# A change to a kernel

A Trainium2 kernel in raw Bass. Each change is traced through the code before it is run; then its result is given, and at the end why.

## The inputs

From the reference program:

~~~python
D_MODEL = 1024
BATCH = 1
SEQ = 512
DEPTH = 4
N_MIXERS = 3
N_ATTN_LAYERS = (DEPTH + 2) // 3
N_CONV_LAYERS = (DEPTH + 1) // 3
N_POOL_LAYERS = DEPTH // 3
N_HEADS = 8
HEAD_DIM = D_MODEL // N_HEADS // 2
ROT_DIM = HEAD_DIM // 4
ROPE_THETA = 500000.0
Q_BLOCK = 128
LAMBDA_STD = 0.1
CONV_WIDTH = 31
POOL_WINDOWS = (2, 4, 8, 16)
N_POOL_GROUPS = len(POOL_WINDOWS)
POOL_GROUP = D_MODEL // N_POOL_GROUPS
D_FF = int(math.ceil(8 * D_MODEL / 3 / 256) * 256)
ALPHA = float((2 * DEPTH) ** 0.25)
BETA = float((8 * DEPTH) ** -0.25)
LN_EPS = 1e-5
kernel_name = 'hybrid_diffattn_conformer_pool_deepnorm'
_drawn_inputs = setup_inputs
def setup_inputs(seed: int = 0) -> dict:
    key = jax.random.key(seed)
    ks = jax.random.split(key, 24)
    D = D_MODEL
    f32 = jnp.float32
    nrm = lambda k, shape, s: jax.random.normal(k, shape, f32) * s
    return {
        'x': nrm(ks[0], (BATCH, SEQ, D), 1.0),
        'attn_wqkv': nrm(ks[1], (N_ATTN_LAYERS, D, 3 * D), D ** -0.5),
        'attn_wo': nrm(ks[2], (N_ATTN_LAYERS, D, D), BETA * D ** -0.5),
        'attn_lambda': nrm(ks[3], (N_ATTN_LAYERS, 4, HEAD_DIM), LAMBDA_STD),
        'attn_subln_g': 1.0 + nrm(ks[4], (N_ATTN_LAYERS, 2 * HEAD_DIM), 0.02),
        'conv_pw1_w': nrm(ks[5], (N_CONV_LAYERS, D, 2 * D), D ** -0.5),
        'conv_pw1_b': nrm(ks[6], (N_CONV_LAYERS, 2 * D), 0.02),
        'conv_dw_w': nrm(ks[7], (N_CONV_LAYERS, CONV_WIDTH, D), CONV_WIDTH ** -0.5),
        'conv_dw_b': nrm(ks[8], (N_CONV_LAYERS, D), 0.02),
        'conv_ln_g': 1.0 + nrm(ks[9], (N_CONV_LAYERS, D), 0.02),
        'conv_ln_b': nrm(ks[10], (N_CONV_LAYERS, D), 0.02),
        'conv_pw2_w': nrm(ks[11], (N_CONV_LAYERS, D, D), BETA * D ** -0.5),
        'conv_pw2_b': nrm(ks[12], (N_CONV_LAYERS, D), 0.02),
        'pool_w': nrm(ks[13], (N_POOL_LAYERS, N_POOL_GROUPS, POOL_GROUP, POOL_GROUP), BETA * POOL_GROUP ** -0.5),
        'pool_b': nrm(ks[14], (N_POOL_LAYERS, D), 0.02),
        'pool_scale': 1.0 + nrm(ks[15], (N_POOL_LAYERS, D), 0.1),
        'ffn_w13': nrm(ks[16], (DEPTH, D, 2 * D_FF), D ** -0.5),
        'ffn_w2': nrm(ks[17], (DEPTH, D_FF, D), BETA * D_FF ** -0.5),
        'ln1_g': 1.0 + nrm(ks[18], (DEPTH, D), 0.02),
        'ln1_b': nrm(ks[19], (DEPTH, D), 0.02),
        'ln2_g': 1.0 + nrm(ks[20], (DEPTH, D), 0.02),
        'ln2_b': nrm(ks[21], (DEPTH, D), 0.02),
    }
def setup_inputs(seed=0):
    import zlib
    import numpy as np
    out = dict(_drawn_inputs(seed))
    spreads = {}
    factors = {'attn_lambda': 5.94,
     'attn_subln_g': 22.256,
     'conv_pw1_b': 8.0,
     'conv_dw_b': 8.0,
     'conv_ln_g': 24.937,
     'conv_ln_b': 23.495,
     'conv_pw2_b': 4.548,
     'pool_b': 4.57,
     'pool_scale': 3.584}
    for name, (base, spread) in spreads.items():
        noise = np.random.default_rng([zlib.crc32(name.encode()), seed]).standard_normal(out[name].shape)
        drawn = base * np.exp(spread * noise) if base else spread * noise
        out[name] = __import__('jax').numpy.asarray(drawn.astype(out[name].dtype))
    for name, factor in factors.items():
        out[name] = (out[name] * factor).astype(out[name].dtype)
    return out
~~~

## The kernel

This version passes the check below. Parts that the changes do not touch are left out, as marked.

~~~python
import math
from contextlib import ExitStack
import numpy as np
import concourse.bass as bass
from concourse import mybir
D, SEQ, DEPTH = 1024, 512, 4
P = 128
KD = D // P
TB = SEQ // P
BANK = 512
HEADS, HD = 8, 64
ROT = HD // 4
CONV_W = 31
PAD = CONV_W - 1
WINDOWS = (2, 4, 8, 16)
DFF = int(math.ceil(8 * D / 3 / 256) * 256)
FC = DFF // P
ALPHA = float((2 * DEPTH) ** 0.25)
EPS = 1e-5
RING = 4
LEAD = 2
TAIL = 4
ORDER = (2, 3, 0, 1)
UNIT = 8 * P
IN_ORDER = (0, 1, 2, 3)
PE_TAPS = (8, 8, 9, 9, 9, 9, 9, 9)
DIAGS = 16
MIXER = ("attention", "convolution", "pooling")
UNITS = {"attention": (("v", KD), ("qk", 2 * HEADS), ("wo", KD)),
         "convolution": (("pw1", 2 * KD), ("pw2", KD)),
         "pooling": ()}
def lambda_init(i):
    return 0.8 - 0.6 * math.exp(-0.3 * i)
def tap_starts(stream):
    starts = [0]
    for c in range(stream, KD, 2):
        starts.append(starts[-1] + CONV_W - PE_TAPS[c])
    return starts
def order_of(n):
    around_pooling = n // 2 < DEPTH and (MIXER[n // 2 % 3] == "pooling" and n % 2 == 0
                                         or n % 2 == 1 and n // 2 + 1 < DEPTH and MIXER[(n // 2 + 1) % 3] == "pooling")
    return IN_ORDER if around_pooling else ORDER
def to_pooling(b):
    return b % 2 == 0 and 0 < b < 2 * DEPTH and MIXER[b // 2 % 3] == "pooling"
def turned_before(b):
    return sum(TB for k in range(b) if not to_pooling(k))
def first_units():
    at, n = {}, 0
    for i in range(DEPTH):
        for stage, count in UNITS[MIXER[i % 3]] + (("up", 2 * FC), ("down", FC)):
            at[i, stage] = n
            n += count
    return at, n
AHEAD = 2
AHEAD_STAGES = ("v", "pw1", "up")
def ahead_starts():
    at, _ = first_units()
    return sorted(n for (i, stage), n in at.items() if stage in AHEAD_STAGES)
def ahead_place(u):
    for n, start in enumerate(ahead_starts()):
        if start <= u < start + AHEAD:
            return n, u - start
    return None
def ring_number(u):
    return u - AHEAD * sum(start <= u for start in ahead_starts())
def slot_user_before(u):
    place = ahead_place(u)
    if place:
        return ahead_starts()[place[0] - 1] + place[1] if place[0] else None
    for before in range(u - RING, -1, -1):
        if not ahead_place(before) and ring_number(before) == ring_number(u) - RING:
            return before
    return None
def up_bank(i, stage):
    return 4 if order_of(2 * i + (stage == "up") - 1) == ORDER else 0
def first_half(b):
    return slice(2 * P, SEQ) if order_of(b - 1) == ORDER else slice(0, 2 * P)
def second_half(b):
    return slice(0, 2 * P) if order_of(b - 1) == ORDER else slice(2 * P, SEQ)
def column_layout():
    at, n = {}, 0
    for j in range((DEPTH + 2) // 3):
        at["subln_g", j] = n
        n += 1
    for j in range((DEPTH + 1) // 3):
        for name, count in (("pw1_b", 2 * KD), ("dw_b", KD), ("dw_w", CONV_W * KD)):
            at[name, j] = n
            n += count
    return at, n
C_IDENT, C_MASK, C_COS, C_SIN = 0, P, 2 * P, 2 * P + SEQ
C_ALL = C_SIN + SEQ
GROUPS = len(WINDOWS)
EDGE = max(WINDOWS)
B_FIRST, B_EDGE = GROUPS * P, 2 * GROUPS * P
B_ALL = B_EDGE + GROUPS * EDGE
def build(nc, x, wqkv, wo, lam, pw1, cln_g, cln_b, pw2, pw2_b, pool_w, pool_b, pool_s, w13, w2, g1, b1, g2, b2,
          columns, constants, bands, out):
    f32, f32r, bf16 = mybir.dt.float32, mybir.dt.float32r, mybir.dt.bfloat16
    ALU, ACT, AX = mybir.AluOpType, mybir.ActivationFunctionType, mybir.AxisListType
# ... lines 100 to 102 left out
    def sb(name, shape, dt=f32):
        return ctx.enter_context(nc.sbuf_tensor(name, shape, dt))
    def sem(name):
        return ctx.enter_context(nc.semaphore(name))
# ... lines 107 to 114 left out
    xT_lo = sb("xT_lo", [P, KD, SEQ], f32r)
    hid = sb("hid", [P, FC * SEQ])
    raw = sb("raw", [P, RING, UNIT])
    w_hi = sb("w_hi", [P, RING, UNIT], f32r)
# ... lines 119 to 125 left out
    cst = sb("cst", [P, C_ALL])
    ident = cst[:, C_IDENT:C_IDENT + P]
    ident_b = sb("ident_b", [P, P], bf16)
    mask_b = sb("mask_b", [P, P], bf16)
# ... lines 130 to 135 left out
    var_eps = sb("var_eps", [P, 2])
    rstd = sb("rstd", [P, 2])
    row_sum = sb("row_sum", [P, 2])
    neg_mean = sb("neg_mean", [P, 2])
    sq_sum = sb("sq_sum", [P, 2])
    neg_half = sb("neg_half", [P, TB])
    neg_max = sb("neg_max", [P, 2, 2])
    den = sb("den", [P, 2, 2])
    rden = sb("rden", [P, 2, 2])
    eps_den = sb("eps_den", [P, 2, TB])
    o_sq = sb("o_sq", [P, TB])
    coef = sb("coef", [P, 2])
    o_nat = sb("o_nat", [P, TB, P])
    o_ms = sb("o_ms", [P, TB])
    o_rstd = sb("o_rstd", [P, TB])
    v_nat = hid[:, 0:TB * D].rearrange("p (t n) -> p t n", t=TB)
    oT0 = TB * D
    qk0 = oT0 + KD * SEQ
    qkT = hid[:, qk0:qk0 + 4 * SEQ].rearrange("p (r s n) -> p r s n", r=2, s=2)
    glu = hid[:, 0:KD * (PAD + SEQ)]
    dw0 = KD * (PAD + SEQ)
    diag = prob.rearrange("p a b n -> p (a b n)").rearrange("p (s n) -> p s n", n=P)
    z_nat = hid[:, 0:TB * D].rearrange("p (t n) -> p t n", t=TB)
    cln_g_rows, cln_b_rows = mix_gb[:, 0, :], hid[:, dw0 + KD * SEQ:dw0 + KD * SEQ + D]
    warm = sb("warm", [P, 1])
    pT = hid[:, 0:KD * SEQ].rearrange("p (k n) -> p k n", n=SEQ)
    pool_wt = prob.rearrange("p a b n -> p a (b n)")
    band = diff.rearrange("p a n -> p (a n)")
    band_edge = diffT[:, 0, 0:GROUPS * EDGE]
    ps = ctx.enter_context(nc.psum_tensor("ps", [P, 8, BANK], f32))
    T_BANK, S_BANK = 3, 4
    def o_bank(j):
        return 0 if j == HEADS - 1 else 2
    raw_loaded = [sem(f"raw_loaded{r}") for r in range(RING)]
    x_loaded, col_loaded, cst_loaded, lam_loaded = sem("x_loaded"), sem("col_loaded"), sem("cst_loaded"), sem("lam_loaded")
    ln_loaded, mix_loaded, stored = sem("ln_loaded"), sem("mix_loaded"), sem("stored")
    w_hi_done, w_lo_done, w_used = sem("w_hi_done"), sem("w_lo_done"), sem("w_used")
    a_hi_done, a_lo_done = sem("a_hi_done"), sem("a_lo_done")
    gate_done, gated = sem("gate_done"), sem("gated")
    y_ready, var_ready, rstd_ready, x_new = sem("y_ready"), sem("var_ready"), sem("rstd_ready"), sem("x_new")
    xT_ready, xT_hi_done, xT_lo_done = sem("xT_ready"), sem("xT_hi_done"), sem("xT_lo_done")
# ... lines 177 to 191 left out
    rope_lanes = [(n + half_rot) % ROT if n < ROT else n for n in range(32)]
    diag_done, diag_used = sem("diag_done"), sem("diag_used")
    chain_step = [sem("chain_step0"), sem("chain_step1")]
    conv_ready, cvar_done, crstd_done, ccentred, cnormed, swished, cback, chi_done, clo_done = (
        sem("conv_ready"), sem("cvar_done"), sem("crstd_done"), sem("ccentred"), sem("cnormed"), sem("swished"),
        sem("cback"), sem("chi_done"), sem("clo_done"))
    dve_step = sem("dve_step")
    def gated_before(i, stage):
        n = 0
        for j in range(i):
            n += FC + (KD if MIXER[j % 3] == "convolution" else 0)
        return n + (KD if stage == "up" and MIXER[i % 3] == "convolution" else 0)
    def chunks_before(i, stage):
        n = 0
        for j in range(i + 1):
            if j == i and stage != "down":
                return n
            if MIXER[j % 3] == "attention":
                n += KD
            if j < i:
                n += FC
        return n
    def weight_hi(u):
        place = ahead_place(u)
        return f_hi[:, place[1], :] if place else w_hi[:, ring_number(u) % RING, :]
    def weight_lo(u):
        place = ahead_place(u)
        return f_lo[:, place[1], :] if place else w_lo[:, ring_number(u) % RING, :]
    def loaded(u):
        return 16 * (u // RING + 1)
    def next_unit(i, half):
        if half == 0:
            return unit0[i, "up"]
        first = UNITS[MIXER[(i + 1) % 3]]
        return unit0[i + 1, first[0][0] if first else "up"]
    block = ctx.enter_context(nc.Block())
    @block.sync
    def _(sp):
        def load(u, src, i=None):
            r = u % RING
            step = 0 if i is None else i * RING
            if u >= RING:
                sp.wait_ge(w_hi_done, step + (u - RING + 1))
                sp.wait_ge(w_lo_done, step + (u - RING + 1))
            sp.dma_start(raw[:, r, :] if len(src.shape) == 2 else raw[:, r, :].rearrange("p (k n) -> p k n", n=src.shape[2]),
                         src).then_inc(raw_loaded[r], 16)
        def by_rows(w, c):
            return w[bass.ds(c * P, P), 0:D] if not isinstance(c, int) else w[c * P:(c + 1) * P, 0:D]
        def by_columns(w, c):
            v = w.rearrange("(k p) n -> p k n", p=P)
            return v[:, :, bass.ds(c, P)]
        def load_rows(w, u0, n):
            k = n % RING
            for c in range(k):
                load(u0 + c, by_rows(w, c))
            if n >= RING:
                with sp.Fori(0, n // RING) as i:
                    for c in range(RING):
                        load(u0 + k + c, by_rows(w, i * RING + (k + c)), i)
        def load_pairs(w, u0, n, first, second):
            for c in range(2):
                load(u0 + 2 * c, by_columns(w, first + c * P))
                load(u0 + 2 * c + 1, by_columns(w, second + c * P))
            with sp.Fori(0, n // 2 - 1) as i:
                for c in range(2):
                    for s, start in enumerate((first, second)):
                        load(u0 + RING + 2 * c + s, by_columns(w, i * (2 * P) + (start + (2 + c) * P)), i)
        for t in ORDER:
            sp.dma_start(x_nat[:, t, :], x[t * P:(t + 1) * P, :]).then_inc(x_loaded, 16)
        sp.dma_start(cst[:, :], constants).then_inc(cst_loaded, 16)
# ... lines 262 to 279 left out
    def _(pool):
# ... lines 281 to 287 left out
        for i in range(DEPTH):
            mixer = MIXER[i % 3]
            for half, (g, b) in enumerate(((g1, b1), (g2, b2))):
# ... lines 291 to 324 left out
                if half == 0 and mixer == "convolution":
                    pool.wait_ge(mix_loaded, 16)
                    pool.dma_start(cln_g_rows, cln_g[i // 3:i // 3 + 1, :].to_broadcast([P, D])).then_inc(mix_loaded, 16)
                    pool.dma_start(cln_b_rows, cln_b[i // 3:i // 3 + 1, :].to_broadcast([P, D])).then_inc(mix_loaded, 16)
                    pool.wait_ge(xT_ready, TB * (n + 1))
                    for t in ORDER:
# ... lines 331 to 343 left out
    def _(act):
        def split_w(u, i=None, scale=RING):
            r = u % RING
            step = 0 if i is None else i * scale
            turns = 0 if i is None else i * (16 * (scale // RING))
            act.wait_ge(raw_loaded[r], turns + loaded(u))
            if slot_user_before(u) is not None:
                act.wait_ge(w_used, step + (slot_user_before(u) + 1))
            nc.scalar.activation(weight_hi(u), raw[:, r, :], ACT.Copy).then_inc(w_hi_done, 1)
        def split_a(src, slot):
            nc.scalar.activation(a_hi[:, slot, :], src, ACT.Copy).then_inc(a_hi_done, 1)
        def transposed(b, s):
            t = order_of(b - 1)[s]
            act.wait_ge(xT_ready, TB * b + s + 1)
            src = ps[:, 2 * t:2 * t + 2, :].rearrange("p b (k n) -> p (b k) n", n=P)
            if to_pooling(b):
                nc.scalar.activation(pT[:, :, t * P:(t + 1) * P], src, ACT.Copy).then_inc(pT_done, 1)
            else:
                nc.scalar.activation(xT_hi[:, :, t * P:(t + 1) * P], src, ACT.Copy).then_inc(xT_hi_done, 1)
# ... lines 363 to 366 left out
            def pair(c, it=None):
                for k in range(1 if c == 0 else 0, 2):
                    split_w(u0 + 2 * c + LEAD + k, it)
                step = 0 if it is None else it * RING
                act.wait_ge(w_used, step + (u0 + 2 * c + which + 1))
                if g0 + c >= 2:
                    act.wait_ge(gated, (0 if it is None else it * 2) + (g0 + c - 1))
                kind = dict(bias=bias(c)) if bias else {}
                nc.scalar.activation(gate[:, c % 2, :], ps[:, bank + 2 * (c % 2) + which, :], func, **kind).then_inc(gate_done, 1)
# ... lines 376 to 388 left out
            def chunk(c, it=None):
                arrived(c, it)
                if c >= RING:
                    act.wait_ge(w_used, (0 if it is None else it * RING) + (u0 + c - RING + 1))
                src = hid[:, base + c * SEQ:base + (c + 1) * SEQ] if it is None else \
                    hid[:, bass.ds(it * (RING * SEQ) + (base + c * SEQ), SEQ)]
                split_a(src, c % RING)
# ... lines 396 to 412 left out
            def squares(s):
                t = order_of(b - 1)[s]
                act.wait_ge(mean_ready, TB * (b - 1) + s + 1)
                nc.scalar.activation(ps[:, 2 * t:2 * t + 2, :], x_nat[:, t, :].rearrange("p (b n) -> p b n", b=2), ACT.Square,
                                     bias=neg_mean[:, s % 2:s % 2 + 1], accum_out=sq_sum[:, s % 2:s % 2 + 1]).then_inc(sq_done, 1)
# ... lines 418 to 435 left out
        act.wait_ge(cst_loaded, 16)
        nc.scalar.activation(ident_b[:, :], ident, ACT.Copy).then_inc(setup_act, 1)
        nc.scalar.activation(mask_b[:, :], cst[:, C_MASK:C_MASK + P], ACT.Copy).then_inc(setup_act, 1)
        for s in range(TB):
# ... lines 440 to 445 left out
        for i in range(DEPTH):
            mixer = MIXER[i % 3]
            if mixer == "attention":
# ... lines 449 to 458 left out
                def at(it, n, base):
                    return base if it is None else it * (2 * n) + base
                def exps(j, c, it):
                    k = TB * (H0 + j) + c
                    act.wait_ge(max_done, at(it, TB, k + 1))
                    w = (c + 1) * P
                    for m in range(2):
                        e = nc.scalar.activation(prob[:, c % 2, m, 0:w], ps[:, S_BANK + 2 * (c % 2) + m, 0:w], ACT.Exp,
                                                 bias=neg_max[:, c % 2, m:m + 1], accum_out=den[:, c % 2, m:m + 1])
                    e.then_inc(exp_done, 1)
                def turned(j, c, it):
                    act.wait_ge(diff_turned, at(it, TB, TB * (H0 + j) + c + 1))
                    w = (c + 1) * P
                    nc.scalar.activation(diffT[:, c % 2, 0:w], ps[:, T_BANK, 0:w], ACT.Copy).then_inc(diffT_done, 1)
                def square(j, it):
                    act.wait_ge(pv_done, at(it, TB, TB * (H0 + j + 1)))
                    for c in range(TB):
                        e = nc.scalar.activation(gate[:, 0, c * P:(c + 1) * P], ps[:, o_bank(j), c * P:(c + 1) * P], ACT.Square,
                                                 accum_out=o_sq[:, c:c + 1])
                    e.then_inc(o_squared, 1)
                def out_head(j, it):
                    act.wait_ge(o_turned, at(it, 1, H0 + j + 1))
                    lo = oT0 + j * SEQ
                    dst = hid[:, lo:lo + SEQ] if it is None else hid[:, bass.ds(it * (2 * SEQ) + lo, SEQ)]
                    nc.scalar.activation(dst, ps[:, o_bank(j), :], ACT.Copy, scale=gain[:, i // 3:i // 3 + 1]).then_inc(oT_done, 1)
                def step(j, it=None):
# ... lines 485 to 510 left out
                def chunk(c):
                    act.wait_ge(oT_done, H0 + c + 1)
                    if c >= RING:
                        act.wait_ge(w_used, w0 + c - RING + 1)
                    split_a(hid[:, oT0 + c * SEQ:oT0 + (c + 1) * SEQ], c % RING)
                square(y - 1, None)
                exps(y, 0, None)
# ... lines 518 to 549 left out
            elif mixer == "convolution":
                c0 = col["pw1_b", i // 3] + KD
                tap_at = [col["dw_w", i // 3] + c * CONV_W + k for c in range(KD) for k in range(PE_TAPS[c])]
                def diagonal(n):
                    if n >= DIAGS:
                        act.wait_ge(diag_used, n - DIAGS + 1)
                    nc.scalar.activation(diag[:, n % DIAGS, :], ident, ACT.Copy,
                                         scale=cols[:, tap_at[n]:tap_at[n] + 1]).then_inc(diag_done, 1)
                up(i, "pw1", KD, ACT.Sigmoid, lambda c: cols[:, c0 + c:c0 + c + 1])
                nc.scalar.activation(warm[:, :], neg_half[:, 0:1], ACT.Silu).then_inc(setup_act, 1)
                w0 = unit0[i, "pw2"]
                act.wait_ge(col_loaded, 16)
                for n in range(sum(PE_TAPS)):
                    if n == DIAGS:
                        for c in range(LEAD, RING):
                            split_w(w0 + c)
                    diagonal(n)
                for s, t in enumerate(ORDER):
                    act.wait_ge(cnormed, s + 1)
                    nc.scalar.activation(z_nat[:, t, :], z_nat[:, t, :], ACT.Silu).then_inc(swished, 1)
                    act.wait_ge(cback, s + 1)
                    src = ps[:, 2 * t:2 * t + 2, :].rearrange("p b (k n) -> p (b k) n", n=P)
                    nc.scalar.activation(xT_hi[:, :, t * P:(t + 1) * P], src, ACT.Copy).then_inc(chi_done, 1)
                for c in range(RING, KD):
                    split_w(w0 + c)
                blocks(i, 0)
            else:
                blocks(i, 0)
            up(i, "up", FC, ACT.Silu, None)
            g0 = gated_before(i, "up")
            def arrived(c, it):
                act.wait_ge(gated, (0 if it is None else it * RING) + (g0 + c + 1))
            down(i, "down", FC, 0, arrived)
            blocks(i, 1)
    @block.vector
    def _(dve):
        steps = [0]
        def link(ins, it=None, per=0):
            steps[0] += 1
            ins.then_inc(dve_step, 1)
            dve.wait_ge(dve_step, steps[0] if it is None else it * per + steps[0])
        def split_w(u, it=None):
            r = u % RING
            dve.wait_ge(w_hi_done, (0 if it is None else it * RING) + (u + 1))
            nc.vector.tensor_tensor(weight_lo(u), raw[:, r, :], weight_hi(u).bitcast(f32), ALU.subtract).then_inc(w_lo_done, 1)
        def split_a(src, slot, n):
            dve.wait_ge(a_hi_done, n)
            nc.vector.tensor_tensor(a_lo[:, slot, :], src, a_hi[:, slot, :].bitcast(f32), ALU.subtract).then_inc(a_lo_done, 1)
        def down(i, stage, n, base):
            u0, a0 = unit0[i, stage], chunks_before(i, stage)
            def chunk(c, it=None):
                src = hid[:, base + c * SEQ:base + (c + 1) * SEQ] if it is None else \
                    hid[:, bass.ds(it * (RING * SEQ) + (base + c * SEQ), SEQ)]
                split_a(src, c % RING, (0 if it is None else it * RING) + (a0 + c + 1))
            chunk(0)
# ... lines 605 to 618 left out
        def normalise(i, half, s, last_unit, onward):
# ... lines 620 to 643 left out
            nc.vector.tensor_scalar(var_eps[:, part], sq_sum[:, part], 1.0 / D, EPS, ALU.mult, ALU.add).then_inc(var_ready, 1)
            if s and onward:
                transposed(n + 1, s - 1)
            dve.wait_ge(ln_centred, TB * n + s + 1)
            dve.wait_ge(rstd_ready, TB * n + s + 1)
            nc.vector.scalar_tensor_tensor(xs, centred, rstd[:, part], ln_gb[:, 1, :], ALU.mult, ALU.add).then_inc(x_new, 1)
        def transposed(b, s):
            t = order_of(b - 1)[s]
            dve.wait_ge(xT_hi_done, turned_before(b) + s + 1)
            src = ps[:, 2 * t:2 * t + 2, :].rearrange("p b (k n) -> p (b k) n", n=P)
            at = slice(t * P, (t + 1) * P)
            nc.vector.tensor_tensor(xT_lo[:, :, at], src, xT_hi[:, :, at].bitcast(f32), ALU.subtract).then_inc(xT_lo_done, 1)
        def blocks(i, half, last_unit):
            b = 2 * i + half + 1
            onward = b < 2 * DEPTH and not to_pooling(b)
            from_pooling = b % 2 and MIXER[i % 3] == "pooling"
            def split_ahead():
                for k in range(AHEAD):
                    split_w(next_unit(i, half) + k)
            if onward and not from_pooling:
                split_ahead()
            for s in range(TB):
                if s == TB - 1 and from_pooling:
                    split_ahead()
                normalise(i, half, s, last_unit, onward)
# ... lines 669 to 689 left out
        for i in range(DEPTH):
            mixer = MIXER[i % 3]
            if mixer == "attention":
# ... lines 693 to 695 left out
                PER = 2 * (4 * 2 + 2)
                def at(it, n, base):
                    return base if it is None else it * (2 * n) + base
                def head_max(j, c, it):
                    k = TB * (H0 + j) + c
                    dve.wait_ge(s_ready, at(it, TB, k + 1))
                    src = ps[:, S_BANK + 2 * (c % 2):S_BANK + 2 * (c % 2) + 2, 0:(c + 1) * P]
                    nc.vector.tensor_reduce(neg_max[:, c % 2, :], src, AX.X, ALU.max, negate=True).then_inc(max_done, 1)
                def combine(j, c, it):
                    dve.wait_ge(exp_done, at(it, TB, TB * (H0 + j) + c + 1))
                    par, w = c % 2, (c + 1) * P
                    nc.vector.scalar_tensor_tensor(eps_den[:, j % 2, c:c + 1], den[:, par, 0:1], 2 * HD * EPS, den[:, par, 0:1],
                                                   ALU.mult, ALU.mult)
                    link(nc.vector.reciprocal(rden[:, par, 1:2], den[:, par, 1:2]), it, PER)
                    link(nc.vector.scalar_tensor_tensor(coef[:, par:par + 1], den[:, par, 0:1], rden[:, par, 1:2],
                                                        neg_lam[:, j3:j3 + 1], ALU.mult, ALU.mult), it, PER)
                    nc.vector.scalar_tensor_tensor(diff[:, par, 0:w], prob[:, par, 1, 0:w], coef[:, par:par + 1],
                                                   prob[:, par, 0, 0:w], ALU.mult, ALU.add).then_inc(diff_done, 1)
                def mean_square(j, it):
                    dve.wait_ge(o_squared, at(it, 1, H0 + j + 1))
                    nc.vector.tensor_tensor(o_ms[:, :], o_sq[:, :], eps_den[:, j % 2, :], ALU.add).then_inc(o_ms_done, 1)
                def norm_head(j, it):
                    dve.wait_ge(o_rstd_done, at(it, 1, H0 + j + 1))
                    nc.vector.tensor_tensor(o_nat[:, :, :], ps[:, o_bank(j), :].rearrange("p (t n) -> p t n", t=TB),
                                            o_rstd[:, :].unsqueeze(2).to_broadcast([P, TB, P]), ALU.mult).then_inc(o_normed, 1)
                def rope_first(r, it=None):
                    s, scale = r % 2, HD ** -0.5 if r % 2 == 0 else 1.0
                    dve.wait_ge(w_used, (0 if it is None else it * RING) + (u0 + r + 1))
                    nc.vector.scalar_tensor_tensor(mix_scratch[:, s, :], ps[:, s, :], scale, cst[:, C_COS:C_COS + SEQ],
                                                   ALU.mult, ALU.mult)
                    nc.vector.stream_shuffle(rope_scratch[:, s, :], ps[:, s, :], rope_lanes).then_inc(rope_taken, 1)
                def rope_second(r, it=None):
                    s, par, scale = r % 2, r // 2 % 2, HD ** -0.5 if r % 2 == 0 else 1.0
                    dve.wait_ge(rope_taken, at(it, 2, 2 * H0 + r + 1))
                    link(nc.vector.scalar_tensor_tensor(qkT[:, par, s, :], rope_scratch[:, s, :], scale, cst[:, C_SIN:C_SIN + SEQ],
                                                        ALU.mult, ALU.mult), it, PER)
                    nc.vector.tensor_tensor(qkT[:, par, s, :], qkT[:, par, s, :], mix_scratch[:, s, :], ALU.add).then_inc(roped, 1)
# ... lines 733 to 771 left out
                def chunk(c):
                    split_a(hid[:, oT0 + c * SEQ:oT0 + (c + 1) * SEQ], c % RING, a0 + c + 1)
                head_max(y, 0, None)
                head_max(y, 1, None)
# ... lines 776 to 809 left out
            elif mixer == "convolution":
                u0, g0 = unit0[i, "pw1"], gated_before(i, "pw1")
                padded = glu.rearrange("p (k n) -> p k n", n=PAD + SEQ)
                link(nc.vector.memset(padded[:, :, 0:PAD], 0.0))
                starts = [tap_starts(0), tap_starts(1)]
                dws = [hid[:, dw0 + c * SEQ:dw0 + (c + 1) * SEQ] for c in range(KD)]
                def tap(stream, m):
                    d = max(j for j in range(KD // 2) if starts[stream][j] <= m)
                    c, n = 2 * d + stream, m - starts[stream][d]
                    k = CONV_W - 1 - n
                    at = c * (PAD + SEQ) + k
                    src, w = hid[:, at:at + SEQ], col["dw_w", 0] + c * CONV_W + k
                    if n == 0:
                        b = col["dw_b", 0] + c
                        nc.vector.tensor_scalar(dws[c], src, cols[:, w:w + 1], cols[:, b:b + 1],
                                                ALU.mult, ALU.add).then_inc(chain_step[stream], 1)
                    else:
                        dve.wait_ge(chain_step[stream], m)
                        nc.vector.scalar_tensor_tensor(dws[c], src, cols[:, w:w + 1], dws[c],
                                                       ALU.mult, ALU.add).then_inc(chain_step[stream], 1)
                def glued(c):
                    dve.wait_ge(gate_done, g0 + c + 1)
                    dve.wait_ge(w_used, u0 + 2 * c + 1)
                    b = col["pw1_b", 0] + c
                    at = c * (PAD + SEQ) + PAD
                    nc.vector.scalar_tensor_tensor(hid[:, at:at + SEQ], ps[:, up_bank(i, "pw1") + 2 * (c % 2), :], cols[:, b:b + 1], gate[:, c % 2, :],
                                                   ALU.add, ALU.mult).then_inc(gated, 1)
                ALONE, PACE = 8, 6
                totals = [starts[0][-1], starts[1][-1]]
                x_at, y_at = 0, 0
                for c in range(KD):
                    for k in range(1 if c == 0 else 0, 2):
                        split_w(u0 + 2 * c + LEAD + k)
                    if c == 1:
                        dve.wait_ge(gated, g0 + 1)
                        for m in range(ALONE):
                            tap(0, m)
                        x_at = ALONE
                    if c >= 2:
                        dve.wait_ge(gated, g0 + c)
                        for m in range(PACE):
                            tap(1, y_at + m)
                            tap(0, x_at + m)
                        x_at, y_at = x_at + PACE, y_at + PACE
                    glued(c)
                dve.wait_ge(gated, g0 + KD)
                while y_at < totals[1]:
                    tap(1, y_at)
                    y_at += 1
                    if x_at < totals[0]:
                        tap(0, x_at)
                        x_at += 1
                def centred(s, t):
                    dve.wait_ge(conv_ready, s + 1)
                    for h in range(2):
                        st = nc.vector.bn_stats(stats[:, s % 2, h, :], ps[:, 2 * t + h, :])
                    link(st)
                    link(nc.vector.bn_aggr(mean_var[:, s % 2, :], stats[:, s % 2, :, :].rearrange("p h n -> p (h n)")))
                    nc.vector.tensor_scalar(var_eps[:, s % 2:s % 2 + 1], mean_var[:, s % 2, 1:2], EPS, None, ALU.add).then_inc(cvar_done, 1)
                    if s == 0:
                        dve.wait_ge(mix_loaded, 48)
                    nc.vector.scalar_tensor_tensor(z_nat[:, t, :], ps[:, 2 * t:2 * t + 2, :].rearrange("p b n -> p (b n)"),
                                                   mean_var[:, s % 2, 0:1], cln_g_rows, ALU.subtract, ALU.mult).then_inc(ccentred, 1)
                def scaled(s, t):
                    dve.wait_ge(crstd_done, s + 1)
                    dve.wait_ge(ccentred, s + 1)
                    nc.vector.scalar_tensor_tensor(z_nat[:, t, :], z_nat[:, t, :], rstd[:, s % 2:s % 2 + 1], cln_b_rows,
                                                   ALU.mult, ALU.add).then_inc(cnormed, 1)
                def back_lo(s, t):
                    dve.wait_ge(chi_done, s + 1)
                    src = ps[:, 2 * t:2 * t + 2, :].rearrange("p b (k n) -> p (b k) n", n=P)
                    at = slice(t * P, (t + 1) * P)
                    nc.vector.tensor_tensor(xT_lo[:, :, at], src, xT_hi[:, :, at].bitcast(f32), ALU.subtract).then_inc(clo_done, 1)
                w0 = unit0[i, "pw2"]
                for c in range(LEAD, RING):
                    split_w(w0 + c)
                for s, t in enumerate(ORDER):
                    centred(s, t)
                    if s:
                        back_lo(s - 1, ORDER[s - 1])
                    scaled(s, t)
                back_lo(TB - 1, ORDER[TB - 1])
                for c in range(RING, KD):
                    split_w(w0 + c)
                blocks(i, 0, unit0[i, "pw2"] + KD - 1)
# ... lines 895 to 898 left out
            def pair(c, it=None):
                for k in range(1 if c == 0 else 0, 2):
                    split_w(u0 + 2 * c + LEAD + k, it)
                dve.wait_ge(gate_done, (0 if it is None else it * 2) + (g0 + c + 1))
                dve.wait_ge(w_used, (0 if it is None else it * RING) + (u0 + 2 * c + 2))
                dst = hid[:, c * SEQ:(c + 1) * SEQ] if it is None else hid[:, bass.ds(it * (2 * SEQ) + c * SEQ, SEQ)]
                nc.vector.tensor_tensor(dst, gate[:, c % 2, :], ps[:, bank + 2 * (c % 2) + 1, :], ALU.mult).then_inc(gated, 1)
            pair(0)
# ... lines 907 to 911 left out
            blocks(i, 1, unit0[i, "down"] + FC - 1)
    @block.tensor
    def _(pe):
        def exact(dst, lhs, rhs, start, stop, check=False):
            nc.tensor.matmul(dst, lhs[0], rhs[0], start=start, stop=False, skip_group_check=check)
            nc.tensor.matmul(dst, lhs[0], rhs[1], start=False, stop=False, skip_group_check=check)
            return nc.tensor.matmul(dst, lhs[1], rhs[0], start=False, stop=stop, skip_group_check=check)
        def split_ready(u, it=None):
            step = 0 if it is None else it * RING
            pe.wait_ge(w_hi_done, step + (u + 1))
            pe.wait_ge(w_lo_done, step + (u + 1))
        def up_unit(u, bank, it=None, part=None):
            if part != 1:
                split_ready(u, it)
            ks = range(KD) if part is None else range(part * KD // 2, (part + 1) * KD // 2)
            for k in ks:
                w = [x[:, k * P:(k + 1) * P] for x in (weight_hi(u), weight_lo(u))]
                m = exact(ps[:, bank, :], w, (xT_hi[:, k, :], xT_lo[:, k, :]), k == 0, k == KD - 1)
            if part != 0:
                m.then_inc(w_used, 1)
        def up_columns(u, bank, at):
            split_ready(u)
            for k in range(KD):
                w = [x[:, k * P:(k + 1) * P] for x in (weight_hi(u), weight_lo(u))]
                m = exact(ps[:, bank, at], w, (xT_hi[:, k, at], xT_lo[:, k, at]), k == 0, k == KD - 1)
            return m
# ... lines 938 to 940 left out
            def pair(c, it=None):
                if g0 + c >= 2:
                    pe.wait_ge(gated, (0 if it is None else it * 2) + (g0 + c - 1))
                for s in range(2):
                    up_unit(u0 + 2 * c + s, bank + 2 * (c % 2) + s, it)
# ... lines 946 to 956 left out
        def down_block(acts, u, t, start, stop, half=None):
            lhs = [a[:, t * P:(t + 1) * P] for a in acts]
            for h in range(2):
                m = exact(ps[:, 2 * t + h, :], lhs, [w[:, h * BANK:(h + 1) * BANK] for w in (weight_hi(u), weight_lo(u))], start, stop)
            return m
        def chunk_ready(n, it=None):
            step = 0 if it is None else it * RING
            pe.wait_ge(a_hi_done, step + n)
            pe.wait_ge(a_lo_done, step + n)
        def turn(b, s):
            t = order_of(b - 1)[s]
            if b:
                pe.wait_ge(x_new, TB * (b - 1) + s + 1)
            for k in range(KD):
                m = nc.tensor.transpose(ps[:, 2 * t + k // 4, (k % 4) * P:(k % 4 + 1) * P], x_nat[:, t, k * P:(k + 1) * P], ident)
            m.then_inc(xT_ready, 1)
        def pool_turn(b, t):
# ... lines 974 to 987 left out
        def turned(b):
            pe.wait_ge(xT_hi_done, turned_before(b + 1))
            pe.wait_ge(xT_lo_done, turned_before(b + 1))
        def v_block(u0, c, t):
            return down_block((xT_hi[:, c, :], xT_lo[:, c, :]), u0 + c, t, c == 0, c == KD - 1)
        def ahead(b, k):
            if k == 0:
                pe.wait_ge(xT_hi_done, turned_before(b) + 2)
                pe.wait_ge(xT_lo_done, turned_before(b) + 2)
            i, stage = b // 2, "up" if b % 2 else UNITS[MIXER[b // 2 % 3]][0][0]
            u0 = unit0[i, stage]
            if stage == "v":
                split_ready(u0 + k)
                for t in order_of(b - 1)[:2]:
                    v_block(u0, k, t)
            else:
                up_columns(u0 + k, up_bank(i, stage) + k, first_half(b))
        def turns_end(b):
            ahead(b, 0)
            turn(b, 2)
            ahead(b, 1)
            turn(b, 3)
            ahead(b, 2)
# ... lines 1011 to 1013 left out
            def acts(c):
                return a_hi[:, c % RING, :], a_lo[:, c % RING, :]
            def chunk(c, it=None):
                chunk_ready(a0 + c + 1, it)
                split_ready(u0 + c, it)
                for s, t in enumerate(first_banks):
                    if c == 0 and s == 2:
                        bank_free()
                    m = down_block(acts(c), u0 + c, t, c == 0, False)
                m.then_inc(w_used, 1)
# ... lines 1024 to 1036 left out
            def acts(c):
                return a_hi[:, c % RING, :], a_lo[:, c % RING, :]
# ... lines 1039 to 1064 left out
        for i in range(DEPTH):
            mixer = MIXER[i % 3]
            if mixer == "attention":
# ... lines 1068 to 1082 left out
                def at(it, n, base):
                    return base if it is None else it * (2 * n) + base
                def unit(r, it=None, part=None):
                    if r >= 2 and part != 1:
                        pe.wait_ge(rope_taken, at(it, 2, 2 * H0 + r - 1))
                    up_unit(u0 + r, r % 2, it, part)
# ... lines 1089 to 1105 left out
                def turn_diff(j, c, it):
                    k = TB * (H0 + j) + c
                    pe.wait_ge(diff_done, at(it, TB, k + 1))
                    if k:
                        pe.wait_ge(diffT_done, at(it, TB, k))
                    for kc in range(c + 1):
                        e = nc.tensor.transpose(ps[:, T_BANK, kc * P:(kc + 1) * P], diff[:, c % 2, kc * P:(kc + 1) * P], ident)
                    e.then_inc(diff_turned, 1)
                def values(j, c, it):
                    k = TB * (H0 + j) + c
                    if c == 0 and H0 + j and j < HEADS - 1:
                        pe.wait_ge(oT_done, at(it, 1, H0 + j))
                    pe.wait_ge(diffT_done, at(it, TB, k + 1))
                    for kc in range(c + 1):
                        lo = kc * D + j * P
                        v = hid[:, lo:lo + P] if it is None else hid[:, bass.ds(it * (2 * P) + lo, P)]
                        e = nc.tensor.matmul(ps[:, o_bank(j), c * P:(c + 1) * P], diffT[:, c % 2, kc * P:(kc + 1) * P], v,
                                             start=kc == 0, stop=kc == c)
                    e.then_inc(pv_done, 1)
                def turn_head(j, it):
                    pe.wait_ge(o_normed, at(it, 1, H0 + j + 1))
                    for c in range(TB):
                        e = nc.tensor.transpose(ps[:, o_bank(j), c * P:(c + 1) * P], o_nat[:, c, :], ident)
                    e.then_inc(o_turned, 1)
# ... lines 1130 to 1162 left out
                z = y + 1
                def part(c, t, last=False):
                    chunk_ready(a0 + c + 1)
                    split_ready(w0 + c)
                    m = down_block((a_hi[:, c, :], a_lo[:, c, :]), w0 + c, t, c == 0, False)
                    if last:
                        m.then_inc(w_used, 1)
                scores(y, 0, None)
# ... lines 1171 to 1212 left out
                pe.wait_ge(oT_done, H0 + HEADS)
                part(0, 0, True)
                part(1, 0, True)
                part(2, 0, True)
                part(3, 0)
                part(3, 1)
                part(3, 3, True)
                heads += HEADS
                down_end(i, "wo", KD)
            elif mixer == "convolution":
                u0, g0 = unit0[i, "pw1"], gated_before(i, "pw1")
                up(i, "pw1", KD)
                pe.wait_ge(gated, g0 + KD)
                def conv_out(c, t):
                    return ps[:, 2 * t + c // 4, (c % 4) * P:(c % 4 + 1) * P]
                def chain(c, t):
                    at = dw0 + c * SEQ + t * P
                    return nc.tensor.matmul(conv_out(c, t), hid[:, at:at + P], ident, start=False, stop=c % 4 == 3)
                def chain_ready(c):
                    pe.wait_ge(chain_step[c % 2], tap_starts(c % 2)[c // 2 + 1])
                n = 0
                for c in range(KD):
                    for k in range(PE_TAPS[c]):
                        n += 1
                        pe.wait_ge(diag_done, n)
                        for t in range(TB):
                            at = c * (PAD + SEQ) + k + t * P
                            m = nc.tensor.matmul(conv_out(c, t), hid[:, at:at + P], diag[:, (n - 1) % DIAGS, :],
                                                 start=c % 4 == 0 and k == 0, stop=False)
                        m.then_inc(diag_used, 1)
                for c in range(KD - 2):
                    chain_ready(c)
                    for t in range(TB):
                        chain(c, t)
                for c in range(KD - 2, KD):
                    chain_ready(c)
                for t in ORDER:
                    for c in range(KD - 2, KD):
                        m = chain(c, t)
                    m.then_inc(conv_ready, 1)
                w0, b = unit0[i, "pw2"], 2 * i + 1
                def back(s):
                    t = ORDER[s]
                    pe.wait_ge(swished, s + 1)
                    for c in range(KD):
                        m = nc.tensor.transpose(conv_out(c, t), z_nat[:, t, c * P:(c + 1) * P], ident)
                    m.then_inc(cback, 1)
                def first_units_of(s):
                    t = ORDER[s]
                    pe.wait_ge(chi_done, s + 1)
                    pe.wait_ge(clo_done, s + 1)
                    for c in range(RING):
                        if s == 0:
                            split_ready(w0 + c)
                        m = down_block((xT_hi[:, c, :], xT_lo[:, c, :]), w0 + c, t, c == 0, False)
                        if s == TB - 1:
                            m.then_inc(w_used, 1)
                def later_units(s):
                    t = ORDER[s]
                    for c in range(RING, KD):
                        if s == 0:
                            split_ready(w0 + c)
                        m = down_block((xT_hi[:, c, :], xT_lo[:, c, :]), w0 + c, t, False, c == KD - 1)
                        if s == TB - 1:
                            m.then_inc(w_used, 1)
                    if s < TB - 1:
                        m.then_inc(y_ready, 1)
# ... lines 1280 to 1289 left out
            else:
                b = 2 * i + 1
                def pooled_out(t):
                    pe.wait_ge(pT_done, t + 1)
                    for g in range(GROUPS):
                        half = (g % 2) * 2 * P
                        for part in range(2):
                            m = nc.tensor.matmul(ps[:, 2 * t + g // 2, half:half + 2 * P], pT[:, 2 * g + part, t * P:(t + 1) * P],
                                                 pool_wt[:, part, g * 2 * P:(g + 1) * 2 * P],
                                                 start=g % 2 == 0 and part == 0, stop=g % 2 == 1 and part == 1)
                    m.then_inc(y_ready if t < TB - 1 else pw_done, 1)
                pe.wait_ge(pool_scaled, 2)
# ... lines 1302 to 1327 left out
def pooling_bands():
    c = np.zeros((P, B_ALL), np.float32)
    frm, to = np.arange(P)[:, None], np.arange(P)[None, :]
    for g, w in enumerate(WINDOWS):
        near = (frm <= to) & (frm > to - w)
        c[:, g * P:(g + 1) * P] = near / np.float32(w) - np.eye(P)
        c[:, B_FIRST + g * P:B_FIRST + (g + 1) * P] = near / np.minimum(to + 1, w).astype(np.float32) - np.eye(P)
        c[:, B_EDGE + g * EDGE:B_EDGE + (g + 1) * EDGE] = (frm - P > to[:, :EDGE] - w) / np.float32(w)
    return c
def kernel(**inputs):
# ... lines 1338 to 1340 left out
    at, n = column_layout()
    columns = np.zeros((P, n), np.float32)
    def put(name, j, v):
        v = v.reshape(-1, P).T
        columns[:, at[name, j]:at[name, j] + v.shape[1]] = v
    for j in range(a["attn_subln_g"].shape[0]):
        put("subln_g", j, a["attn_subln_g"][j])
    for j in range(a["conv_pw1_b"].shape[0]):
        put("pw1_b", j, a["conv_pw1_b"][j])
        put("dw_b", j, a["conv_dw_b"][j])
        taps = a["conv_dw_w"][j].reshape(CONV_W, KD, P).transpose(2, 1, 0)
        columns[:, at["dw_w", j]:at["dw_w", j] + CONV_W * KD] = taps.reshape(P, KD * CONV_W)
    send = {
        "x": a["x"][0], "wqkv": a["attn_wqkv"], "wo": a["attn_wo"], "lam": a["attn_lambda"].reshape(-1, 4 * HD),
# ... lines 1355 to 1362 left out
    for name, v in send.items():
        arrays[f"in_{name}"] = np.ascontiguousarray(v)
        aps[name] = nc.dram_tensor(f"in_{name}", v.shape, mybir.dt.from_np(v.dtype), kind="ExternalInput").ap()
    out = nc.dram_tensor("out", (SEQ, D), mybir.dt.float32, kind="ExternalOutput").ap()
# ... lines 1367 to 1370 left out
~~~

## The check

Each version is built for the chip and then run in the instruction-level simulator with its race detector on. The run must end, and the outputs must be finite and agree with the reference within bounds. A version can fail by a data race, a semaphore race, a deadlock, NaN or inf, wrong values, a read of memory that it has not written, or a refusal by the build. The simulator fills memory that was never written with NaN and refuses most reads of bytes that still belong to an earlier tile.

## Change 1, to the kernel above

~~~diff
--- before.py
+++ after.py
@@ -23,7 +23,7 @@
 ORDER = (2, 3, 0, 1)
 UNIT = 8 * P
 IN_ORDER = (0, 1, 2, 3)
-PE_TAPS = (8, 8, 9, 9, 9, 9, 9, 9)
+PE_TAPS = (10, 10, 10, 10, 10, 10, 11, 11)
 DIAGS = 16
 MIXER = ("attention", "convolution", "pooling")
 UNITS = {"attention": (("v", KD), ("qk", 2 * HEADS), ("wo", KD)),
@@ -845,13 +845,16 @@
                         for m in range(ALONE):
                             tap(0, m)
                         x_at = ALONE
+                    if c == KD - 1:
+                        glued(c)
                     if c >= 2:
                         dve.wait_ge(gated, g0 + c)
                         for m in range(PACE):
                             tap(1, y_at + m)
                             tap(0, x_at + m)
                         x_at, y_at = x_at + PACE, y_at + PACE
-                    glued(c)
+                    if c < KD - 1:
+                        glued(c)
                 dve.wait_ge(gated, g0 + KD)
                 while y_at < totals[1]:
                     tap(1, y_at)
@@ -1230,26 +1233,42 @@
                     return nc.tensor.matmul(conv_out(c, t), hid[:, at:at + P], ident, start=False, stop=c % 4 == 3)
                 def chain_ready(c):
                     pe.wait_ge(chain_step[c % 2], tap_starts(c % 2)[c // 2 + 1])
-                n = 0
-                for c in range(KD):
-                    for k in range(PE_TAPS[c]):
-                        n += 1
-                        pe.wait_ge(diag_done, n)
-                        for t in range(TB):
-                            at = c * (PAD + SEQ) + k + t * P
-                            m = nc.tensor.matmul(conv_out(c, t), hid[:, at:at + P], diag[:, (n - 1) % DIAGS, :],
-                                                 start=c % 4 == 0 and k == 0, stop=False)
-                        m.then_inc(diag_used, 1)
+                taps = [(c, k) for c in range(KD) for k in range(PE_TAPS[c])]
+                early = len(taps) - DIAGS
+                def tap(n, t):
+                    c, k = taps[n]
+                    at = c * (PAD + SEQ) + k + t * P
+                    return nc.tensor.matmul(conv_out(c, t), hid[:, at:at + P], diag[:, n % DIAGS, :],
+                                            start=c % 4 == 0 and k == 0, stop=False)
+                def last_taps(t, last=False):
+                    for n in range(early, len(taps)):
+                        if t == ORDER[0]:
+                            pe.wait_ge(diag_done, n + 1)
+                        m = tap(n, t)
+                        if last:
+                            m.then_inc(diag_used, 1)
+                def last_chains(t):
+                    for c in range(KD - 2, KD):
+                        chain_ready(c)
+                        m = chain(c, t)
+                    m.then_inc(conv_ready, 1)
+                for n in range(early):
+                    pe.wait_ge(diag_done, n + 1)
+                    for t in range(TB):
+                        m = tap(n, t)
+                    m.then_inc(diag_used, 1)
                 for c in range(KD - 2):
                     chain_ready(c)
                     for t in range(TB):
                         chain(c, t)
-                for c in range(KD - 2, KD):
-                    chain_ready(c)
-                for t in ORDER:
-                    for c in range(KD - 2, KD):
-                        m = chain(c, t)
-                    m.then_inc(conv_ready, 1)
+                last_taps(ORDER[0])
+                last_taps(ORDER[1])
+                last_chains(ORDER[0])
+                last_taps(ORDER[2])
+                last_chains(ORDER[1])
+                last_taps(ORDER[3], True)
+                last_chains(ORDER[2])
+                last_chains(ORDER[3])
                 w0, b = unit0[i, "pw2"], 2 * i + 1
                 def back(s):
                     t = ORDER[s]
~~~

### Trace

**Step 1. The hunks.**
- `PE_TAPS` becomes (10,10,10,10,10,10,11,11). It feeds `tap_starts`, `tap_at`, the diagonal count, `diag_done`, `diag_used` and `chain_step`.
- The DVE convolution loop issues `glued(7)` ahead of the c = 7 taps. It touches `gated`, `gate`, PSUM, and glu channel 7 in `hid`.
- The PE convolution is reordered. The first `early` taps run as before and chains 0..5 follow. The last 16 taps and chains 6, 7 then run one time block at a time, with `conv_ready` raised between them. It touches `ps` banks 0..7, `hid`, `diag`, `diag_used` and `conv_ready`.

**Step 2. Tap counts.**
The new sum is 6·10 + 2·11 = 82. The DVE share is 31−10 = 21 for channels 0..5 and 20 for channels 6 and 7. `tap_starts(0)` and `tap_starts(1)` are both [0,21,42,63,83].
PE taps run k = 0..PE_TAPS−1, and DVE taps run k = 30 down to 31−21 = 10 (11 for channels 6 and 7). Together they cover 0..30 exactly once. The first DVE tap of each channel still has n = 0 and adds the bias.
`chain_ready(6)` waits for `chain_step[0] >= 83` and `chain_ready(7)` for `chain_step[1] >= 83`. DVE drains both streams to `totals` = 83, so the counts are reachable.

**Step 3. DVE loop by hand.**
- c = 1: stream 0 taps 0..7, x_at = 8.
- c = 2: taps (1, 0..5) and (0, 8..13), leaving x = 14, y = 6.
- c = 4: (1, 12..17) and (0, 20..25). Tap m = 21 starts channel 2, which needs `gated >= g0+3`; the wait is g0+4.
- c = 5: (1, 18..23). Tap m = 21 starts channel 3, which needs g0+4; the wait is g0+5.
- c = 7: `glued(7)` comes first, then the wait for g0+7, then (1, 30..35) on channel 3 and (0, 38..43). Tap m = 42 starts channel 4, which needs g0+5. This leaves x = 44, y = 36.

The final loop takes the rest after `dve.wait_ge(gated, g0 + KD)`. Every source channel has arrived before its taps.

**Step 4. Can the early `glued(7)` deadlock or collide?**
It waits for `gate_done >= g0+8` and `w_used >= u0+15`. ACT's gate 7 waits for `gated >= g0+6`, as does PE's pair 7 (`g0 + c - 1`). Both are met by `glued(5)`, issued two trips earlier. No waited value depends on the moved taps.
It writes `hid` columns from 7·542+30 = 3824 to 4335. The c = 7 taps read channels 3, 2 and 4 and write from `dw0` = 4336 upwards, so they are disjoint.
The wait for g0+7 with increment g0+8 already issued uses increments of one engine only, and the Trainium skill page on PSUM calls the VectorE queue strict FIFO. That closes it.

**Step 5. Does the diagonal ring hold?**
`early` = 82−16 = 66. ACT's last diagonal, n = 81, waits for `diag_used >= 66`. The early loop supplies exactly 66, each on the t = 3 matmul of its tap. Slots for n = 66..81 are 2..15, 0, 1, all distinct, and no later diagonal overwrites them. `last_taps(ORDER[0])` waits for `diag_done` 67..82, and the three later calls follow on the same engine. The last call raises `diag_used` by 16, to 82. The ring holds.

**Step 6. Accumulation flags.**
`start` is true at (c=0,k=0) and (c=4,k=0). Those are n = 0 and n = 40, both early, once per t. Late taps are c = 6, k = 6..10 (n = 66..70) and c = 7, k = 0..10 (n = 71..81). They go to bank 2t+1 with `start=False`. Channel 7's columns have cleared bits, so its first tap overwrites them and the rest accumulate. `chain(3,t)` closes bank 2t, and `chain(7,t)` closes bank 2t+1 after all its taps. Sums are complete for each t when `last_chains(t)` runs.

**Step 7. PSUM banks against DVE.**
The PE order is: late taps t=2, late taps t=3, chains t=2 (`conv_ready` 1), late taps t=0, chains t=3 (`conv_ready` 2), late taps t=1, chains t=0, chains t=1.
After `conv_ready` 1, DVE reads banks 4 and 5 while PE writes banks 1 and 7. After 2, DVE reads banks 6 and 7 while PE writes banks 3 and 1. These are separate banks.

**Step 8. SBUF against DVE: what else does `conv_ready` release?**
Apart from its own `dve_step` links, `centred(s, t)` waits only for `conv_ready, s + 1` (and `mix_loaded` at s = 0). It then writes `z_nat[:, t, :]`, where `z_nat = hid[:, 0:TB * D]`. That aliases `glu = hid[:, 0:KD * (PAD + SEQ)]`, which is 0..4335. In the old order every tap matmul preceded the first `conv_ready`. Now some taps come after it.
Late taps read channel 6 (3252..3793) and channel 7 (3794..4335).
- s = 0, t = 2: DVE writes 2048..3071. Late taps for t = 0 and t = 1 start at 3252 or above, so nothing overlaps.
- s = 1, t = 3: DVE writes 3072..4095 once `conv_ready >= 2`. PE issues `last_taps(ORDER[3], True)`, t = 1, after the matmul that raises it to 2. For c = 6, k = 6 it reads from 3252+6+128 = 3386 to 3513. For c = 7, k = 0 it reads 3922..4049, and for k = 10 it reads 3932..4059. All lie inside 3072..4095.

**Step 9. Does anything else order that pair?**
Ahead of the s = 1 write, DVE waits on `conv_ready` 2, its own `dve_step` links, and `crstd_done` and `ccentred` from s = 0. `crstd_done` comes from the s = 0 variance. None of these comes from PE work later than `chain(7,3)`.
`diag_used` does reach 82 after those reads, but DVE has no wait on it in this path. On the PE side, `last_taps` for t = 1 waits for nothing. The reads and the write are on independent engines with no semaphore between them, which the architecture page names as a real hazard. If the write lands first, the taps for t = 1 read centred values.

**Step 10. Remaining places.**
- s = 2, t = 0: writes 0..1023 after `conv_ready` 3. Its chains follow all the taps, and chains read only from 4336 up, so it is clean.
- s = 3: also after every tap.
- The ACT `Silu` on `z_nat[:, 2, :]` touches 2048..3071 only.
- `back(0)` follows all the chains on PE.

**Step 11. Weighing.**
Counts, flags, banks and the ring close, and no deadlock was found. One fault stands: the write of `z_nat[:, 3, :]` is unordered with PE's late reads of glu channels 6 and 7 for t = 1. It needs no unseen line and exists on every schedule as a missing order. Wrong values would follow only on some timings. The forecast is that the race detector reports a data race in `hid`.

Verdict before the run: it fails with a data race (chance of passing: 4 in 100).

### Result

The version failed with a data race.

~~~text
RaceCondition: Single-core race (core 0)
WRITE(hid) without proper synchronization with prior op READ(hid) which is PE instruction #3637, but this WRITE is only synchronized with PE instructions through #3636.
Prior Instruction I-8446 :  PE Matmult out=[dt.float32@ps_set+1792:[[4096, 128], [1, 128]]] in=[dt.float32@prob_set+256:[[2048, 128], [1, 128]], dt.float32@hid_set+3386:[[11264, 128], [1, 128]]] start_tensor_calc=False stop_tensor_calc=False tile_size=(128, 128) tile_position=(0, 0)  update:S[diag_used]++1
Current Instruction I-4200 : DVE TensorScalarPtr out=[dt.float32@hid_set+3072:[[11264, 128], [1, 1024]]] in=[dt.float32@ps_set+3072:[[4096, 128], [1, 1024]], dt.float32@mean_var_set+2:[[4, 128], [1, 1]], dt.float32@mix_gb_set:[[2048, 128], [1, 1024]]] op0=AluOpType.subtract reverse0=False op1=AluOpType.mult reverse1=False apply_transpose=False is_tensor_scalar_addr=False is_scalar_tensor_tensor=True is_tensor_tensor_scan=False negate_second_output=False  update:S[ccentred]++1
~~~

## Trying a fix

Steps 8 and 9 found this. PE #3637 reads `hid` from 3386 for tap 66 at t = 1; the DVE write from 3072 is ordered only through #3636. The write needs `diag_used` at `sum(PE_TAPS)`, 82; waiting there keeps PE's new order.

~~~diff
--- before.py
+++ after.py
@@ -872,4 +872,6 @@
                     if s == 0:
                         dve.wait_ge(mix_loaded, 48)
+                    if s == 1:
+                        dve.wait_ge(diag_used, sum(PE_TAPS))
                     nc.vector.scalar_tensor_tensor(z_nat[:, t, :], ps[:, 2 * t:2 * t + 2, :].rearrange("p b n -> p (b n)"),
                                                    mean_var[:, s % 2, 0:1], cln_g_rows, ALU.subtract, ALU.mult).then_inc(ccentred, 1)
~~~

The 82nd `diag_used` increment sits on the last tap at t = 1, so the s = 1 write follows every late read. `MIXER` and `DEPTH` give one convolution layer, so 82 is the final count. Before it PE waits for nothing that `centred(1)` supplies, so no deadlock appears. The s = 0 write ends at 3071, below channel 6. What remains is an unseen consumer, such as the load of `pool_wt` over `diag`, that relied on the old order. Chance of passing: 88 in 100.

The patched version passed the check.

The run confirms that the added wait orders the s = 1 write after the late reads at t = 1, and no second fault showed; the patched version was not run on a chip. The patch cures the fault. It gives up the overlap of that write with the t = 1 taps and keeps every line of the change. The write needs all 16 of those taps finished, so the count is no larger than needed. The printed lines show no other write of `z_nat` that needs such a wait.

## Why change 1 failed

The rule comes from the Trainium skill's architecture page: engines run independently, and unsynchronised access to the same memory is a real hazard. A semaphore orders only the work before its increment. The same `z_nat` lines passed before because every tap matmul preceded the first `conv_ready`.

On a chip, the t = 1 taps could therefore be computed from centred values (not run).

The trace in hindsight. Steps 8 and 9 decided it: they give the write range, the reads inside it and the release by `conv_ready` that the message bears out. The failing run settles that no unseen wait orders the pair. The patched version keeps the tap counts, the early `glued(7)` and the late-tap order, so its pass bears out the closings of steps 2 to 7 in the simulator. The bank argument rested on printed lines. The deadlock argument of step 4 rested on the printed bodies of `pair` on ACT and PE, while the lines that call them are left out.

To carry over. When work is moved past a semaphore increment that used to follow all of it, list every buffer the waiter reads or writes, aliases of the moved work's operands included, and compare the ranges for each block in the order actually used, wherever at least one side writes; in PSUM compare banks and quadrants, reads against reads included.
